# A change to a kernel

A Trainium2 kernel in raw Bass. Each change is traced through the code before it is run; then its result is given, and at the end why.

## The inputs

From the reference program:

~~~python
D_MODEL = 1024
BATCH = 1
SEQ = 512
DEPTH = 1
CTX_LEN = 256
GRID_W = 64
ROPE_THETA = 10000.0
NORM_EPS = 1e-6
Q_BLOCK = 128
A_HEADS = 4
A_HEAD_DIM = 64
A_WIDTH = A_HEADS * 2 * A_HEAD_DIM
B_HEADS = 8
B_NOPE = 64
B_ROPE = 32
B_VDIM = 64
B_Q_RANK = 256
B_KV_RANK = 128
B_WIDTH = B_HEADS * B_VDIM
MIX_WIDTH = A_WIDTH + B_WIDTH
IN_WIDTH = 3 * A_WIDTH + B_Q_RANK + B_KV_RANK + B_ROPE
SPLIT_POINTS = (A_WIDTH, 2 * A_WIDTH, 3 * A_WIDTH, 3 * A_WIDTH + B_Q_RANK,
                3 * A_WIDTH + B_Q_RANK + B_KV_RANK)
FFN_HIDDEN = -(-8 * D_MODEL // (3 * 256)) * 256
DEPTH_2 = 2
HEAD_DIM = 64
A_HEADS_2 = 8
A_KV_HEADS = 2
NB_KH_MAX = 8
NB_KW = 16
C_HEADS = 16
C_KV_HEADS = 2
C_WINDOW = 128
D_FF = 2816
CONV_W = 3
LN_EPS = 1e-5
RMS_EPS = 1e-6
NEG = -1e30
DN_ALPHA = (2 * DEPTH_2) ** 0.25
DN_BETA = (8 * DEPTH_2) ** -0.25
N_EVEN = (DEPTH_2 + 1) // 2
N_ODD = DEPTH_2 // 2
A_Q = A_HEADS_2 * HEAD_DIM
A_KV = A_KV_HEADS * HEAD_DIM
B_W = B_HEADS * HEAD_DIM
def setup_inputs(seed=0):
    out = dict(first_inputs(seed))
    for name, value in second_inputs(seed + 1).items():
        if name != "x":
            out[name + "_2"] = value
    return out
def setup_inputs(seed=0):
    import zlib
    import numpy as np
    out = dict(_drawn_inputs(seed))
    spreads = {}
    factors = {'b_ada': 4.52,
     'q_a_norm': 8.0,
     'kv_a_norm': 8.0,
     'w_q_up': 2.722,
     'diff_lambda': 4.334,
     'diff_subln': 6.333,
     'ctx_2': 5.414,
     'ada_b_2': 5.933,
     'ev_q_gain_2': 8.0,
     'ev_k_gain_2': 8.0,
     'ev_rpb_2': 8.0,
     'od_sink_2': 8.0,
     'ffn_conv_b_2': 8.0}
    for name, (base, spread) in spreads.items():
        noise = np.random.default_rng([zlib.crc32(name.encode()), seed]).standard_normal(out[name].shape)
        drawn = base * np.exp(spread * noise) if base else spread * noise
        out[name] = __import__('jax').numpy.asarray(drawn.astype(out[name].dtype))
    for name, factor in factors.items():
        out[name] = (out[name] * factor).astype(out[name].dtype)
    return out
~~~

## The kernel

This version passes the check below. Parts that the changes do not touch are left out, as marked.

~~~python
import math
from contextlib import ExitStack
import numpy as np
import concourse.bass as bass
from concourse import mybir
F32 = mybir.dt.float32
F32R = mybir.dt.float32r
ALU = mybir.AluOpType
ACT = mybir.ActivationFunctionType
AX = mybir.AxisListType
P = 128
D = 1024
# ... lines 13 to 18 left out
LAT, CTX, ALL = (2, 3, 4, 5), (0, 1), (0, 1, 2, 3, 4, 5)
# ... lines 20 to 41 left out
        self.sem, self.unit, self.n, self.at, self.counting = sem, unit, 0, {}, True
    def up(self, key=0):
        self.n += self.unit
        self.at[key] = self.n
        return self.sem, self.unit
# ... lines 47 to 77 left out
class Kit:
    def __init__(self, nc, t, out, ctx):
        self.t, self.out = t, out
        def sb(name, n, dt=F32, st=ctx):
            return st.enter_context(nc.sbuf_tensor(name, [P, n], dt))
# ... lines 83 to 87 left out
        for L in (1, 2):
# ... lines 89 to 91 left out
        self.ACC = sb("ACC", 2048)
# ... lines 93 to 98 left out
        self.CS = sb("CS", 32)
        self.SM = sb("SM", 256)
        self.NLT = sb("NLT", 4)
        self.PS = ctx.enter_context(nc.psum_tensor("PS", [P, 8, 512], F32))
        self.att, self.split_att, self.ff = [], [], []
        for L in range(3):
# ... lines 105 to 156 left out
        self.dv_row = sig("dv_row")
# ... lines 158 to 161 left out
        self.dv_mod = sig("dv_mod")
# ... lines 163 to 217 left out
        self.ident, self.ones = self.con("ident"), self.con("ones")
        self.bank = {}
    def cols(self, name, i=0, n=None):
        a, b = CC[name]
        return self.COLS[:, a + i:(a + i + n) if n else b]
# ... lines 223 to 228 left out
    def mod(self, layer, vec, which):
        i = (layer * 8 + vec * 4 + which) * 8
        return self.MOD[:, i:i + 8]
    def ps(self, key):
        return self.PS[:, self.bank.get(key, 0), :]
# ... lines 234 to 236 left out
    def part(self, j, u):
        if j:
            return self.reg(0, 7168 + 2048 * u, 9216 + 2048 * u, 2)
        return self.ring(0, u + 1, 2, 1024)
# ... lines 241 to 267 left out
    def reg(self, L, a, b, c=None):
# ... lines 269 to 285 left out
    def halves(self, L):
        F, out = self.ff[L], []
        for part in ("HH", "HL"):
            out.append([(F[part] if gi == 0 else F[part + "c"])[:, 0:8 * len(tts) * P].rearrange("p (c t) -> p c t", c=8)
# ... lines 290 to 325 left out
    def scores(self, name, n):
        b = 2 * (n % 2) if name == "B" else self.ring_bank(n)
        return self.PS[:, b:b + 2, :].rearrange("p b n -> p (b n)")
    def turned_banks(self, name):
        return 4 if name == "B" else 6
    def result(self, name, q):
        return self.ps(("out", name, q))[:, 0:P] if name == "B" else self.PS[:, self.result_bank(name, q), 384:512]
# ... lines 333 to 343 left out
PROJ = [
    [("k", 512, 512, ALL), ("b", 1792, 160, CTX), ("b", 1536, 416, LAT), ("q", 0, 512, LAT), ("v", 1024, 512, ALL)],
    [("kva", 512, 256, ALL), ("qa", 0, 512, ALL), ("kb", 1280, 512, ALL), ("qb", 768, 512, ALL), ("vb", 1792, 512, ALL)],
    [("kva", 1024, 256, LAT + CTX), ("q2", 0, 512, LAT), ("q2", 512, 512, LAT)],
# ... lines 348 to 355 left out
WOUT_TT = [LAT, LAT + CTX, LAT]
CHUNKS = [WIDE, NARROW, WIDE]
PLAN = [ffn_plan(c) for c in CHUNKS]
GROUPS = [[(0, LAT)], [(0, LAT), (1, CTX)], [(0, LAT)]]
# ... lines 360 to 384 left out
def sync_program(k, e, w):
# ... lines 386 to 452 left out
    for j in range(2):
        for u in range(4):
            if (j, u) == (1, 3):
                first(0)
            e.dma_start(k.part(j, u), wk(t["w_ada"], 2 * u, 2, 1024 * j, 1024)).then_inc(*k.part_in[4 * j + u].up())
# ... lines 458 to 468 left out
    for L in (1, 2):
# ... lines 470 to 479 left out
def tensor_program(k, e, w):
    PS, ident, ones = k.PS, k.ident, k.ones
    rot = {"set": list(range(8)), "n": 0}
    freed = [[] for _ in range(8)]
    def take(key):
        b = rot["set"][rot["n"] % len(rot["set"])]
        rot["n"] += 1
        k.bank[key] = b
        for s in freed[b]:
            w.wait_ge(*s)
        return b
    def ada(first, last):
        for i in range(first, last):
# ... lines 493 to 495 left out
            for v in vecs(i):
                a = k.ACC[:, v * 1024:(v + 1) * 1024]
                w.wait_ge(*k.con_in())
                if j in (2, 5):
                    for h in range(2):
                        b = take(("ada", i, v, h))
                        w.wait_ge(*k.dv_ada((i, 7, v)))
                        m = e.matmul(PS[:, b, :], ones, a[:, h * 512:(h + 1) * 512], start=True, stop=True)
                        m.then_inc(*k.pe_ada.up((i, v, h) if h == 0 else (i, v)))
                        freed[b] = [k.dv_g((i, v, h))]
                else:
                    b = take(("ada", i, v))
                    w.wait_ge(*k.dv_ada((i, 7, v)))
                    for c in range(8):
                        m = e.matmul(PS[:, b, c:c + 1], a[:, c * P:(c + 1) * P], ones[:, 0:1], start=True, stop=True)
                    m.then_inc(*k.pe_ada.up((i, v)))
                    freed[b] = [k.dv_mod((layer, v, j))]
# ... lines 513 to 516 left out
    def turn_x(L, vec, tts, cs=range(8)):
        w.wait_ge(*k.con_in())
        for c in cs:
            b = take(("xt", L, vec, c))
            for i, tt in enumerate(tts):
                w.wait_ge(*k.x_ready(L, tt))
                m = e.transpose(PS[:, b, i * P:(i + 1) * P], k.x(tt)[:, c * P:(c + 1) * P], ident)
            m.then_inc(*k.pe_xt.up((L, vec, c)))
            freed[b] = [k.dv_ht((L, vec, c)) if c % 2 else k.ac_ht((L, vec, c))]
# ... lines 526 to 537 left out
    def turn(L, u, kind, tt):
        base = scratch(L, u)
        if kind == "b":
            if tt >= 2:
                w.wait_ge(*k.ac_plain((L, u, "cq")))
                b = take(("cq", u))
                for i in range(2):
                    m = e.transpose(PS[:, b, i * P:(i + 1) * P], k.X[:, base + i * P:base + (i + 1) * P], ident)
                m.then_inc(*k.pe_turn.up(("cq", u)))
                freed[b] = [k.dv_turned(("cq", u))]
            w.wait_ge(*k.ac_plain((L, u, "ckv")))
            b = take(("turn", L, u))
            e.transpose(PS[:, b, 0:P], k.X[:, base + 512:base + 640], ident).then_inc(*k.pe_turn.up((L, u)))
            freed[b] = [k.dv_turned((L, u))]
            return
        w.wait_ge(*tile_done(k, L, u, kind, tt))
        b = take(("turn", L, u))
        for i in range(1 if kind == "kva" else 4):
            m = e.transpose(PS[:, b, i * P:(i + 1) * P], k.X[:, base + i * P:base + (i + 1) * P], ident)
        m.then_inc(*k.pe_turn.up((L, u)))
        freed[b] = [k.dv_turned((L, u)) if turned_by_dve(L, u) else k.ac_turned((L, u))]
    def project(L):
        have, late = set(), []
        hh, hl = k.ht(L)
        for pi, (kind, c0, n, tts) in enumerate(PROJ[L]):
            parts = [[x.rearrange("p (a b) -> p a b", a=4) for x in k.weights(L, h, n)] for h in range(2)]
            pairs = unit_pairs(L, pi)
            for pair in pairs:
                vec = int(pair[0][3] < 2)
                if vec not in have:
                    have.add(vec)
                    turn_x(L, vec, CTX if vec else LAT, range(5, 8) if L == 0 and vec else range(8))
                bs = [take(("proj", L, x[0])) for x in pair]
                for h in range(2):
                    wh, wl = parts[h]
                    for b, (u, _, _, tt) in zip(bs, pair):
                        s = slice(tt * P, (tt + 1) * P)
                        for i in range(4):
                            c = 4 * h + i
                            w.wait_ge(*k.dv_plo((L, pi, h, i // 2)))
                            w.wait_ge(*k.ac_hth((L, vec, c)))
                            e.matmul(PS[:, b, 0:n], hh[:, c, s], wh[:, i, :], start=c == 0, stop=False)
                            e.matmul(PS[:, b, 0:n], hh[:, c, s], wl[:, i, :], start=False, stop=False)
                            w.wait_ge(*k.dv_htl((L, vec, c)))
                            m = e.matmul(PS[:, b, 0:n], hl[:, c, s], wh[:, i, :], start=False, stop=c == 7)
                        if h == 1:
                            m.then_inc(*k.pe_proj.up((L, u)))
                            freed[b] = bank_after(L, u, kind, tt)
                    if h == 0:
                        if pair is pairs[-1]:
                            m.then_inc(*k.pe_half.up((L, pi)))
# ... lines 589 to 601 left out
    class Att:
        def __init__(self, name, n_pt):
            self.name, self.n_pt, self.n, self.outs = name, n_pt, 0, 0
            for b in range(6):
                for s in freed[b]:
# ... lines 607 to 617 left out
        def turn(self, i, at, ready):
            T = PS[:, 4:6, :].rearrange("p b n -> p (b n)")
            Pt = k.att[0]["HT"][:, at * 768:(at + 1) * 768]
            for h, a in enumerate((0, 4)):
# ... lines 622 to 625 left out
                for c in range(a, min(6, a + 4)):
                    m = e.transpose(T[:, c * P:(c + 1) * P], Pt[:, c * P:(c + 1) * P], ident)
                m.then_inc(*k.pe_pt.up((self.name, i, h)))
                self.item[("turned", h)] = i
        def out_pair(self, p, n_p, vs):
# ... lines 631 to 633 left out
            for s in freed[b]:
# ... lines 635 to 638 left out
            for c in range(6):
                for j in range(2):
                    o = (n_p + (2 * p + j) % self.n_pt) * 768 + c * P
                    m = e.matmul(PS[64 * j:64 * j + 64, b, 0:P], vs[j](c), k.att[0]["HT"][:, o:o + P],
                                 start=c == 0, stop=c == 5)
            m.then_inc(*k.pe_out.up((self.name, p)))
            freed[b] = [k.ac_out((self.name, p))]
        def close(self):
            for b in range(4):
                freed[b] = [k.ac_exp((self.name, self.n - 1))]
            freed[4] = [k.ac_ptc((self.name, self.item[("turned", 0)]))]
            freed[5] = [k.dv_ptc((self.name, self.item[("turned", 1)]))]
    class PairAtt:
        def __init__(self, name, L, n_p, n_pt):
            self.name, self.n_p, self.n_pt, self.HT = name, n_p, n_pt, k.att[L]["HT"]
        def free(self, b):
            for s in freed[b]:
                w.wait_ge(*s)
        def score_pair(self, p, mms):
# ... lines 658 to 665 left out
            for n in (2 * p, 2 * p + 1):
                for b in range(2):
                    freed[k.ring_bank(n) + b] = [k.ac_exp((self.name, n))]
        def turn(self, i, at, nkt, ready):
            T = PS[:, 6:8, :].rearrange("p b n -> p (b n)")
            Pt = self.HT[:, at * 768:at * 768 + nkt * P]
            for h, a in enumerate(range(0, nkt, 4)):
                w.wait_ge(*ready)
                self.free(6 + h)
                for c in range(a, min(nkt, a + 4)):
                    m = e.transpose(T[:, c * P:(c + 1) * P], Pt[:, c * P:(c + 1) * P], ident)
                m.then_inc(*k.pe_pt.up((self.name, i, h)))
                freed[6 + h] = [k.dv_ptc((self.name, i)) if h else k.ac_ptc((self.name, i))]
# ... lines 679 to 685 left out
        def out_one(self, i, v):
# ... lines 687 to 692 left out
            freed[b] = [k.ac_out((self.name, i))]
        def out_pair(self, p, vs, nkt):
# ... lines 695 to 703 left out
            freed[b] = [k.ac_out((self.name, p))]
# ... lines 705 to 742 left out
    def w_out(L, bg):
        for x in (k.dv_end, k.ac_end, k.pl_end):
            w.wait_ge(*x(("att", L)))
        for i, n in out_order(L):
            tt = WOUT_TT[L][i]
            xh, xl = k.out_parts(L, i)
            b = take(("wo", L, tt, n))
            for c in range(8):
                wh, wl = k.out_weights(L, n, c // 4)
                x = slice(c * P, (c + 1) * P)
                w.wait_ge(*k.ac_xh((L, tt, c // 4)))
                w.wait_ge(*k.dv_wolo((L, n, c // 4, c % 4 // 2)))
                e.matmul(PS[:, b, :], xh[:, x], wh[:, c % 4, :], start=c == 0, stop=False)
                e.matmul(PS[:, b, :], xh[:, x], wl[:, c % 4, :], start=False, stop=False)
                w.wait_ge(*(k.pl_xl if L == 1 else k.dv_xl)((L, tt, c // 4)))
                m = e.matmul(PS[:, b, :], xl[:, x], wh[:, c % 4, :], start=False, stop=c == 7)
            m.then_inc(*k.pe_wout.up((L, tt) if n else (L, tt, 0)))
            freed[b] = [k.dv_yg(("wo", L, tt, n))]
            if n:
                step(bg, 3 if L == 0 else (3, 1, 1, 1, 0, 0)[i])
    def ffn(L, bg):
        F, plan, chunks, groups = k.ff[L], PLAN[L], CHUNKS[L], GROUPS[L]
        HH, HL = k.halves(L)
        for gi, (vec, tts) in enumerate(groups):
            for c in range(8):
                b = take(("fx", L, gi, c))
                for i, tt in enumerate(tts):
                    w.wait_ge(*k.mid_ready(L, tt))
                    m = e.transpose(PS[:, b, i * P:(i + 1) * P], k.x(tt)[:, c * P:(c + 1) * P], ident)
                m.then_inc(*k.pe_xt.up(("f", L, gi, c)))
                freed[b] = [k.dv_y(("fx", L, gi, c)) if c % 2 else k.ac_y(("fx", L, gi, c))]
        def up(pi, gi, wh, wl):
            T = len(groups[gi][1]) * P
            def three(b, j, c, first, last):
                h_, l_ = wh[:, c, j * P:(j + 1) * P], wl[:, c, j * P:(j + 1) * P]
                e.matmul(PS[:, b, 0:T], h_, HH[gi][:, c, :], start=first, stop=False)
                e.matmul(PS[:, b, 0:T], h_, HL[gi][:, c, :], start=False, stop=False)
                return e.matmul(PS[:, b, 0:T], l_, HH[gi][:, c, :], start=False, stop=last)
            if pi == 0:
                bs = [take(("up", L, pi, gi, j)) for j in range(2)]
                for c in range(8):
                    w.wait_ge(*k.dv_lo(("fx", L, gi, c)))
                    w.wait_ge(*k.dv_wlo((L, pi, c // 4)))
                    for j in range(2):
                        m = three(bs[j], j, c, c == 0, c == 7)
                        if c == 7:
                            m.then_inc(*k.pe_up.up((L, pi, gi, j)))
            else:
                bs = []
                for j in range(2):
                    bs.append(take(("up", L, pi, gi, j)))
                    for c in range(8):
                        w.wait_ge(*k.dv_wlo((L, pi, c // 4)))
                        m = three(bs[j], j, c, c == 0, c == 7)
                    m.then_inc(*k.pe_up.up((L, pi, gi, j)))
            if L == 0:
                freed[bs[0]], freed[bs[1]] = [k.ac_y((L, pi, gi))], [k.dv_y((L, pi, gi))]
            else:
                freed[bs[0]], freed[bs[1]] = [k.dv_y((L, pi, gi, 0))], [k.dv_y((L, pi, gi, 1))]
        def down(pi, gi, tt, b, c, n, us):
# ... lines 803 to 805 left out
            s = slice((tt - groups[gi][1][0]) * P, (tt - groups[gi][1][0] + 1) * P)
            for i in range(n):
# ... lines 808 to 810 left out
                e.matmul(PS[:, b, :], ah, wh[:, i, :], start=first, stop=False)
                e.matmul(PS[:, b, :], ah, wl[:, i, :], start=False, stop=False)
                m = e.matmul(PS[:, b, :], al, wh[:, i, :], start=False, stop=last)
            return m
        ups = [pi for pi, q in enumerate(plan) if q[0] == "up"]
        for pi, q in enumerate(plan):
# ... lines 817 to 825 left out
            if g < len(chunks) - 1:
                if c == 0:
                    bs = {tt: take(("down", L, g, h, tt)) for _, tts in groups for tt in tts}
                for gi, (vec, tts) in enumerate(groups):
                    for tt in tts:
                        m = down(pi, gi, tt, bs[tt], c, n, us)
                        if c + n == len(us):
                            m.then_inc(*k.pe_down.up((L, g, h, tt)))
                            freed[bs[tt]] = [k.dv_yg((L, g, h, tt))]
                        elif (gi, tt) == (len(groups) - 1, tts[-1]):
                            m.then_inc(*k.pe_down.up((L, pi)))
            elif h == 1:
                for gi, (vec, tts) in enumerate(groups):
                    for tt in tts:
                        for hh in range(2):
                            b = take(("down", L, g, hh, tt))
                            m = down(pi - 1 + hh, gi, tt, b, 0, n, us)
                            m.then_inc(*k.pe_down.up((L, g, hh, tt)))
                            freed[b] = [k.dv_yg((L, g, hh, tt))]
            step(bg, 2)
        step(bg, 100)
    def rows(j):
        w.wait_ge(*k.ac_cs())
# ... lines 849 to 855 stand in the diff
            if (j, kk) == (0, 1):
                m.then_inc(*k.pe_shift.up("first"))
    def columns(j):
        b = take(("shift", j))
# ... lines 860 to 866 stand in the diff
    for j in range(2):
        freed[row_banks[j][0]], freed[row_banks[j][1]] = [k.ac_row(j)], [k.dv_row(j)]
    rows(0)
    b = rot["n"]
    rot["n"] += 1
    turn_x(0, 1, CTX, range(5))
    after_turns, rot["n"] = rot["n"], b
    columns(0)
    rot["n"] = after_turns
    rows(1)
    columns(1)
    project(0)
    scores_ready(0)
    rot["set"], rot["n"] = [6, 7], 0
    bg = ada(1, 4)
    a = PairAtt("A", 0, 6, 2)
    QT, KT, V = k.reg(0, 0, 2048, 4), k.reg(0, 2048, 5120, 4), k.reg(0, 5120, 8192, 6)
    for i in range(16):
        h, tt = i // 4, LAT[i % 4]
        a.score_pair(i, [full_mm(QT[64 * s:64 * s + 64, h, (tt - 2) * P:(tt - 1) * P], KT[64 * s:64 * s + 64, h, :])
                         for s in range(2)])
        if i >= 3:
            a.out_one(i - 3, lambda c, h=(i - 3) // 4: V[:, c, h * P:(h + 1) * P])
        if i >= 2:
# ... lines 891 to 897 left out
    rot["set"], rot["n"] = list(range(8)), 0
    CQT, CKVT, _ = k.latents()
    todo = []
    def turn_up(g, i, kind):
# ... lines 902 to 904 left out
        b = take(("turn", "up", n))
        o = (n % 3) * 640
        for h in range(4):
            m = e.transpose(PS[0:96, b, h * P:(h + 1) * P], k.X[:, o + 96 * h:o + 96 * h + 96], ident)
        m.then_inc(*k.pe_turn.up(("up", n)))
        freed[b] = [k.dv_turned(("up", n)) if n % 2 else k.ac_turned(("up", n))]
    def turn_cat(tt):
        w.wait_ge(*k.dv_sub(("cat", tt)))
        b = take(("cat", tt))
        for i in range(4):
            m = e.transpose(PS[:, b, i * P:(i + 1) * P], k.x(tt)[:, i * P:(i + 1) * P], ident)
        m.then_inc(*k.pe_turn.up(("cat", tt)))
        freed[b] = [k.ac_cat(tt)]
    w.wait_ge(*k.dv_turned((0, 11)))
    for g in range(2):
        wq, wkv = k.ring(0, 2 + 2 * g, 2, 384), k.ring(0, 3 + 2 * g, 1, 512)
        for i in range(10):
            n = 10 * g + i
            tt = LAT[i] if i < 4 else ALL[i - 4]
            if i < 4:
                w.wait_ge(*k.ring_in[2 + 2 * g](("qup", g)))
                b = take(("proj", "up", n))
                for c in range(2):
                    m = e.matmul(PS[:, b, 0:384], CQT[:, c, (tt - 2) * P:(tt - 1) * P], wq[:, c, :], start=c == 0, stop=c == 1)
                m.then_inc(*k.pe_proj.up(("qup", g, tt)))
            else:
                w.wait_ge(*k.ring_in[3 + 2 * g](("kvup", g)))
                b = take(("proj", "up", n))
                e.matmul(PS[:, b, :], CKVT[:, tt * P:(tt + 1) * P], wkv[:, 0, :], start=True,
                         stop=True).then_inc(*k.pe_proj.up(("kvup", g, tt)))
            freed[b] = [k.ac_plain(("up", n))]
            if n == 0:
                for x in LAT:
# ... lines 938 to 944 left out
    rot["set"], rot["n"] = [6, 7], 0
# ... lines 946 to 950 left out
    for g in range(2):
        QB, KB, VB = b_views(k, g)
        for hp in range(2):
            for tt in LAT:
# ... lines 955 to 958 left out
    rot["set"], rot["n"] = list(range(8)), 0
# ... lines 960 to 965 left out
    for L in (1, 2):
        project(L)
        rot["set"], rot["n"] = [6, 7], 0
# ... lines 969 to 972 left out
        rot["set"], rot["n"] = list(range(8)), 0
# ... lines 974 to 987 left out
def scratch_free(k, L, u):
    spilled = [k.spilled[tt](L) for tt in (ALL if L == 1 else LAT)] if L else []
    if L == 0:
# ... lines 991 to 994 left out
        return [k.pe_turn((0, u - 4))] + ([k.pl_kr((0, u - 4))] if UNITS[0][u - 4][2:] in [("b", tt) for tt in LAT] else [])
# ... lines 996 to 1018 left out
def turned_to(k, L, u):
    _, pi, kind, tt = UNITS[L][u]
    at, lat = slice(tt * P, (tt + 1) * P), slice((tt - 2) * P, (tt - 1) * P)
# ... lines 1022 to 1039 left out
def layer1_items(k):
# ... lines 1041 to 1043 left out
    for part in range(2):
        for hp in range(4):
            for tt in ALL:
                mm, vs = [], []
                for h in ((hp, hp + 4) if part == 0 else (2 * hp, 2 * hp + 1)):
                    s, c = (h // 4, h % 4) if part == 0 else (h % 2, h // 2)
                    q = (QA if part == 0 else QB)[64 * s:64 * s + 64, c, tt * P:(tt + 1) * P]
                    kt = KA[64 * s:64 * s + 64, :] if part == 0 else KB[64 * s:64 * s + 64, c, :]
                    mm.append([(0, 512, q, kt[:, 0:512]), (512, 256, q, kt[:, 512:768])] if tt >= 2 else
                              [(0, 256, q, kt[:, 0:256])])
                    if part == 0:
# ... lines 1055 to 1058 left out
                out.append({"mm": mm, "v": vs, "nk": nk, "nkt": nk // P, "tt": tt, "col": 4 * part + hp,
                            "bias": [2 * hp, 2 * hp + 1] if part and tt >= 2 else None})
    return out
def layer2_items(k):
    QA, KA, VA = k.reg(2, 0, 4096, 8), k.reg(2, 4096, 4864), k.reg(2, 4864, 5632, 6)
    out = []
    for hp in range(8):
        for tt in LAT:
# ... lines 1067 to 1080 left out
def layer0_items(k):
    out = []
    for g in range(2):
        QB, KB, VB = b_views(k, g)
        for hp in range(2):
            for tt in LAT:
# ... lines 1087 to 1119 left out
def vector_program(k, e, w):
    PS, X = k.PS, k.X
    def ada(first, last):
        for i in range(first, last):
            layer, j, _ = ADA[i]
            for c in range(8):
                raw = k.ADAW[:, c % 2 * 1024:(c % 2 + 1) * 1024]
                for v in vecs(i):
                    a, col = k.ACC[:, v * 1024:(v + 1) * 1024], (16 if layer else 0) + v * 8 + c
                    w.wait_ge(*k.ada_landed(i, c))
                    w.wait_ge(*k.ac_cs())
                    if c == 0:
                        if ada_before(i, v) is not None:
                            w.wait_ge(*k.pe_ada((ada_before(i, v), v)))
                        e.tensor_scalar(a, raw, k.CS[:, col:col + 1], None, ALU.mult).then_inc(*k.dv_ada.up((i, c, v)))
                    else:
                        w.wait_ge(*k.dv_ada((i, c - 1, v)))
                        e.scalar_tensor_tensor(out=a, in0=raw, scalar=k.CS[:, col:col + 1], in1=a, op0=ALU.mult,
                                               op1=ALU.add).then_inc(*k.dv_ada.up((i, c, v)))
# ... lines 1139 to 1141 left out
            for v in vecs(i):
                if j in (2, 5):
                    w.wait_ge(*k.gate_in[2 * v + (j == 5)](layer))
                    for h in range(2):
                        g = k.gate(v, j)[:, h * 512:(h + 1) * 512]
                        w.wait_ge(*k.pe_ada((i, v, 0) if h == 0 else (i, v)))
                        e.tensor_tensor(g, g, k.ps(("ada", i, v, h)), ALU.add).then_inc(*k.dv_g.up((i, v, h)))
                else:
                    w.wait_ge(*k.pe_ada((i, v)))
                    e.scalar_tensor_tensor(out=k.mod(layer, v, {0: 0, 1: 1, 3: 2, 4: 3}[j]), in0=k.ps(("ada", i, v))[:, 0:8],
                                           scalar=1.0 if j in (1, 4) else 0.0, in1=k.cols("ba", layer * 48 + j * 8, 8),
                                           op0=ALU.add, op1=ALU.add).then_inc(*k.dv_mod.up((layer, v, j)))
# ... lines 1154 to 1157 left out
    def variance(key, ss, a, inv, eps):
        e.tensor_scalar(a, ss, inv, eps, ALU.mult, ALU.add).then_inc(*k.dv_var.up(key))
# ... lines 1160 to 1162 left out
    def turn_x(L, vec, tts):
        off, n = tts[0] * P, len(tts) * P
        sh, sc = k.mod(L, vec, 0), k.mod(L, vec, 1)
        hh, hl = k.ht(L)
        def low(c):
            w.wait_ge(*k.ac_hth((L, vec, c)))
            e.tensor_tensor(hl[:, c, off:off + n], k.turn_place(L, c, n), hh[:, c, off:off + n].bitcast(F32),
                            ALU.subtract).then_inc(*k.dv_htl.up((L, vec, c)))
        for c in range(8):
            if c % 2:
                w.wait_ge(*k.pe_xt((L, vec, c)))
                w.wait_ge(*k.dv_mod((L, vec, 0)))
                w.wait_ge(*k.dv_mod((L, vec, 1)))
                if c >= 4:
                    w.wait_ge(*k.dv_htl((L, vec, c - 4)))
                elif vec != int(L != 2):
                    w.wait_ge(*k.dv_htl((L, 1 - vec, c + 4)))
                e.tensor_scalar(k.turn_place(L, c, n), k.ps(("xt", L, vec, c))[:, 0:n], sc[:, c:c + 1], sh[:, c:c + 1],
                                ALU.mult, ALU.add).then_inc(*k.dv_ht.up((L, vec, c)))
            if c >= 2:
                low(c - 2)
        low(6)
        low(7)
# ... lines 1186 to 1205 left out
    def head_norm(L, u, src, n, gain, base, width, dst, perm):
# ... lines 1207 to 1210 left out
        e.tensor_reduce(ss, heads(sq, n), AX.X, ALU.add).then_inc(*k.dv_sum.up(key))
# ... lines 1212 to 1245 left out
        ps, base = k.ps(("proj", L, u)), scratch(L, u)
# ... lines 1247 to 1293 left out
    def project(L):
# ... lines 1295 to 1299 left out
        for pi in range(len(PROJ[L])):
            pairs = unit_pairs(L, pi)
            for pair in pairs:
                vec = int(pair[0][3] < 2)
                if vec not in have:
                    have.add(vec)
                    turn_x(L, vec, CTX if vec else LAT)
# ... lines 1307 to 1321 left out
    def lowest(s, table, start, out):
        return e.tensor_tensor_reduce(out=s, in0=s, in1=table, scale=-1.0, scalar=start, op0=ALU.add, op1=ALU.min, accum_out=out)
# ... lines 1324 to 1331 left out
    def mix(i):
# ... lines 1333 to 1341 left out
        e.scalar_tensor_tensor(out=pa, in0=pb, scalar=rho, in1=pa, op0=ALU.mult, op1=ALU.add).then_inc(*k.dv_p.up(("A", i)))
    def pt_tail(name, L, n, nkt, n_p, n_pt):
# ... lines 1344 to 1349 left out
        e.tensor_copy(k.att[L]["HT"][:, o + 512:o + nkt * P], PS[:, k.turned_banks(name) + 1, 0:nkt * P - 512]).then_inc(*k.dv_ptc.up((name, n)))
    def out_weights_low(L, n, h, i):
        hi, lo = k.out_weights(L, n, h)
        x = slice(2 * i, 2 * i + 2)
# ... lines 1354 to 1404 left out
    def layer_norm(stage, L, tt, ready):
# ... lines 1406 to 1424 left out
        if tt == last_tile(L):
            w.wait_ge(*k.dv_sub(key))
            w.wait_ge(*k.lg_in[1]((stage, L)))
            e.tensor_tensor(x, x, lg[:, 1024:2048], ALU.add).then_inc(*k.dv_ln.up(key))
# ... lines 1429 to 1440 left out
    def w_out(L, bg):
# ... lines 1442 to 1447 left out
        def low(i):
            xh, xl = k.out_parts(L, i)
            tt = WOUT_TT[L][i]
            for h in range(2):
                x = slice(h * 512, h * 512 + 512)
# ... lines 1453 to 1463 left out
        for i, tt in enumerate(WOUT_TT[L]):
            for n in range(2):
# ... lines 1466 to 1474 left out
                if L:
# ... lines 1476 to 1478 left out
                    e.scalar_tensor_tensor(out=k.x(tt)[:, n * 512:(n + 1) * 512], in0=old, scalar=ALPHA, in1=y, op0=ALU.mult,
                                           op1=ALU.add).then_inc(*k.dv_x.up(("wo", L, tt, n)))
# ... lines 1481 to 1487 left out
    def ffn(L, bg):
# ... lines 1489 to 1492 left out
        at = {x: i for i, x in enumerate(order)}
        def split_up(pi):
# ... lines 1495 to 1499 left out
            for i, x in enumerate((slice(0, half), slice(half, a * b))):
                w.wait_ge(*k.ac_whi((L, pi, i)))
                e.tensor_tensor(lo[:, x], raw[:, x], hi[:, x].bitcast(F32), ALU.subtract).then_inc(*k.dv_wlo.up((L, pi, i)))
        def residual(g, h, tt):
# ... lines 1504 to 1520 left out
            if L > 0 and g == 0:
                e.scalar_tensor_tensor(out=xs, in0=xs, scalar=ALPHA, in1=y, op0=ALU.mult,
                                       op1=ALU.add).then_inc(*k.dv_x.up((L, g, h, tt)))
            else:
                w.wait_ge(*x_added(k, L, g - 1, h, tt))
                e.tensor_tensor(xs, xs, y, ALU.add).then_inc(*k.dv_x.up((L, g, h, tt)))
# ... lines 1527 to 1536 left out
        for gi, (vec, tts) in enumerate(groups):
            T = len(tts) * P
            sh, sc = k.mod(L, vec, 2), k.mod(L, vec, 3)
# ... lines 1540 to 1546 left out
            for c in range(8):
                if c % 2:
                    y = F["TMP"][:, c % 4 * 512:c % 4 * 512 + T]
                    w.wait_ge(*k.pe_xt(("f", L, gi, c)))
                    w.wait_ge(*k.dv_mod((L, vec, 3)))
                    w.wait_ge(*k.dv_mod((L, vec, 4)))
# ... lines 1553 to 1556 left out
                    e.tensor_scalar(y, k.ps(("fx", L, gi, c))[:, 0:T], sc[:, c:c + 1], sh[:, c:c + 1], ALU.mult,
                                    ALU.add).then_inc(*k.dv_y.up(("fx", L, gi, c)))
# ... lines 1559 to 1563 left out
        for pi, q in enumerate(plan):
# ... lines 1565 to 1569 left out
            if q[0] == "up":
                i = ups.index(pi)
                for gi, (vec, tts) in enumerate(groups):
                    T = len(tts) * P
                    ps = [k.ps(("up", L, pi, gi, j)) for j in range(2)]
# ... lines 1575 to 1580 left out
                    else:
                        z = y[1]
                        for j in range(2):
                            ch = (L - 1) * 132 + j * 22 + q[2]
                            w.wait_ge(*k.ac_y((L, pi, gi, j)))
                            e.scalar_tensor_tensor(out=y[j][:, 1:T], in0=ps[j][:, 0:T - 1], scalar=k.cols("cw", ch, 1),
                                                   in1=y[j][:, 1:T], op0=ALU.mult, op1=ALU.add).then_inc(*k.dv_conv.up((L, pi, gi, j)))
                            w.wait_ge(*k.dv_conv((L, pi, gi, j)))
                            e.scalar_tensor_tensor(out=y[j][:, 0:T - 1], in0=ps[j][:, 1:T], scalar=k.cols("cw", ch + 88, 1),
                                                   in1=y[j][:, 0:T - 1], op0=ALU.mult, op1=ALU.add).then_inc(*k.dv_y.up((L, pi, gi, j)))
# ... lines 1591 to 1603 left out
                        for tt in tts:
                            residual(g, 0, tt)
                            if late is not None:
                                after(late)
                            residual(g, 1, tt)
                            late = tt
                    after(late)
            step(bg, 2)
        step(bg, 100)
    for tt in ALL:
        rms(("x", tt), tt, [])
    LT, lt, lam4 = k.reg(0, 0, 128), k.small("lam", 0, 0, 2), k.rows("lam").rearrange("p (a c b) -> p a c b", a=2, c=2)
    w.wait_ge(*k.row_in())
    e.tensor_tensor(heads(LT, 2), lam4[:, :, 0, :], lam4[:, :, 1, :], ALU.mult).then_inc(*k.dv_sum.up("lam"))
    w.wait_ge(*k.dv_sum("lam"))
    e.tensor_reduce(lt, heads(LT, 2), AX.X, ALU.add).then_inc(*k.dv_lam.up("sum"))
# ... lines 1620 to 1626 stand in the diff
                                   op0=ALU.add, op1=ALU.add).then_inc(*k.dv_mod.up((0, v, j)))
        if j == 0:
            split(0, 0, 0)
    w.wait_ge(*k.ac_lam())
    e.tensor_tensor(k.NLT[:, 0:1], lt[:, 1:2], lt[:, 0:1], ALU.subtract).then_inc(*k.dv_lam.up("diff"))
    w.wait_ge(*k.dv_lam("diff"))
    e.tensor_scalar(k.NLT[:, 0:1], k.NLT[:, 0:1], -LAM_INIT, None, ALU.add).then_inc(*k.dv_lam.up("neg"))
    e.tensor_scalar(k.NLT[:, 1:2], k.cols("sub"), 1.0 - LAM_INIT, None, ALU.mult).then_inc(*k.dv_lam.up("sub"))
    project(0)
    w.wait_ge(*k.dv_lam("neg"))
    def a_tail(i):
        w.wait_ge(*k.pe_pt(("A", i, 1)))
        if i >= 2:
            w.wait_ge(*k.pe_out(("A", i - 2)))
        o = (6 + i % 2) * 768
        e.tensor_copy(k.att[0]["HT"][:, o + 512:o + 768], PS[:, 7, 0:256]).then_inc(*k.dv_ptc.up(("A", i)))
    w.wait_ge(*k.pe_proj((0, UNITS[0][-1][0])))
    bg = ada(1, 4)
    for i in range(18):
        if i < 16:
# ... lines 1647 to 1658 left out
    for i, tt in enumerate(LAT):
        w.wait_ge(*k.ac_sq(("cat", i)))
        e.tensor_reduce(ss[:, 4 * i:4 * i + 4], heads(X[:, 512 * i:512 * i + 512], 4), AX.X,
                        ALU.add).then_inc(*k.dv_sum.up(("cat", i)))
# ... lines 1663 to 1666 left out
    for i, tt in enumerate(LAT):
# ... lines 1668 to 1677 left out
            e.tensor_scalar(QB[:, :, i * P:(i + 1) * P], src, S_B, None, ALU.mult).then_inc(*k.dv_turned.up(("up", n)))
        else:
            e.tensor_copy(KB[:, :, (i - 4) * P:(i - 3) * P], src).then_inc(*k.dv_turned.up(("up", n)))
    w.wait_ge(*k.pe_end("A"))
    for g in range(2):
        for i in range(10):
            n = 10 * g + i
            o, tt = n % 3 * 640, LAT[i] if i < 4 else ALL[i - 4]
# ... lines 1686 to 1694 left out
                e.tensor_copy(ov[:, :, 0:64], ps[:, :, 0:64]).then_inc(*k.dv_bank.up(("up", n)))
# ... lines 1696 to 1703 left out
    for L in (1, 2):
# ... lines 1705 to 1716 left out
def scalar_program(k, e, w):
    t, PS, X = k.t, k.PS, k.X
# ... lines 1719 to 1735 left out
    def turn_x(L, vec, tts):
        off, n = tts[0] * P, len(tts) * P
        sh, sc = k.mod(L, vec, 0), k.mod(L, vec, 1)
        hh, _ = k.ht(L)
        def high(c):
            w.wait_ge(*(k.dv_ht((L, vec, c)) if c % 2 else k.ac_ht((L, vec, c))))
            copy(hh[:, c, off:off + n], k.turn_place(L, c, n)).then_inc(*k.ac_hth.up((L, vec, c)))
        for c in range(8):
            if c % 2 == 0:
                w.wait_ge(*k.pe_xt((L, vec, c)))
                w.wait_ge(*k.dv_mod((L, vec, 0)))
                w.wait_ge(*k.dv_mod((L, vec, 1)))
                if c >= 4:
                    w.wait_ge(*k.dv_htl((L, vec, c - 4)))
                elif vec != int(L != 2):
                    w.wait_ge(*k.dv_htl((L, 1 - vec, c + 4)))
                e.activation(k.turn_place(L, c, n), k.ps(("xt", L, vec, c))[:, 0:n], ACT.Identity, bias=sh[:, c:c + 1],
                             scale=sc[:, c:c + 1]).then_inc(*k.ac_ht.up((L, vec, c)))
            if c >= 2:
                high(c - 2)
        high(6)
        high(7)
    def split(L, pi, h):
# ... lines 1759 to 1764 left out
        for i, x in enumerate((slice(0, 2 * n), slice(2 * n, 4 * n))):
# ... lines 1766 to 1781 left out
        ps, base = k.ps(("proj", L, u)), 0 if kind in ("v", "vb") else scratch(L, u)
# ... lines 1783 to 1815 left out
    def project(L):
        have, late = set(), []
        if L == 0:
            have.add(1)
            turn_x(0, 1, CTX)
        split(L, 0, 1)
        for pi in range(len(PROJ[L])):
            pairs = unit_pairs(L, pi)
            for pair in pairs:
                vec = int(pair[0][3] < 2)
                if vec not in have:
                    have.add(vec)
                    turn_x(L, vec, CTX if vec else LAT)
# ... lines 1829 to 1841 left out
    def power(name, L, n, nk, at, sign=1.0):
# ... lines 1843 to 1845 left out
    def out_weights_high(L, n, h, i):
        hi, _ = k.out_weights(L, n, h)
        x = slice(2 * i, 2 * i + 2)
# ... lines 1849 to 1852 left out
    def pairs(name, L):
        items = items_of(k, L)
        n_p, n_pt = (5, 3) if L == 0 else (4, 4)
        def pt_head(n):
# ... lines 1857 to 1860 left out
            copy(k.att[L]["HT"][:, o:o + width], PS[:, k.turned_banks(name), 0:width]).then_inc(*k.ac_ptc.up((name, n)))
# ... lines 1862 to 1902 left out
    def w_out(L):
# ... lines 1904 to 1909 left out
        def high(i):
# ... lines 1911 to 1914 left out
            for h in range(2):
                x = slice(h * 512, h * 512 + 512)
# ... lines 1917 to 1930 left out
    def ffn(L):
        F, plan, chunks, groups = k.ff[L], PLAN[L], CHUNKS[L], GROUPS[L]
        HH, _ = k.halves(L)
        ups = ups_of(L)
        def split_up(pi):
# ... lines 1936 to 1942 left out
            for i, x in enumerate((slice(0, half), slice(half, a * b))):
                copy(hi[:, x], raw[:, x]).then_inc(*k.ac_whi.up((L, pi, i)))
        split_up(0)
        for gi, (vec, tts) in enumerate(groups):
# ... lines 1947 to 1953 left out
            for c in range(8):
                if c % 2 == 0:
                    w.wait_ge(*k.pe_xt(("f", L, gi, c)))
                    w.wait_ge(*k.dv_mod((L, vec, 3)))
                    w.wait_ge(*k.dv_mod((L, vec, 4)))
# ... lines 1959 to 1968 left out
        for pi, q in enumerate(plan):
# ... lines 1970 to 1973 left out
            if q[0] == "up":
                i = ups.index(pi)
                us = chunks[q[1]]
                for gi, (vec, tts) in enumerate(groups):
                    T = len(tts) * P
                    y = [F["TMP"][:, tmp_place(L, i, gi, j) * 512:tmp_place(L, i, gi, j) * 512 + T] for j in range(2)]
                    for j in range(1 if L == 0 else 2):
                        w.wait_ge(*k.pe_up((L, pi, gi, j)))
                        w.wait_ge(*tmp_free(k, L, i, gi, j))
                        ps = k.ps(("up", L, pi, gi, j))[:, 0:T]
                        if L == 0:
                            e.activation(y[0], ps, ACT.Silu).then_inc(*k.ac_y.up((L, pi, gi)))
                        else:
                            ch = j * 22 + q[2]
                            w.wait_ge(*k.col_in())
                            e.activation(y[j], ps, ACT.Identity, bias=k.cols("cb", (L - 1) * 44 + ch, 1),
                                         scale=k.cols("cw", (L - 1) * 132 + 44 + ch, 1)).then_inc(*k.ac_y.up((L, pi, gi, j)))
# ... lines 1991 to 2008 left out
    e.dma_start(k.COLS[:, :], t["cols"]).then_inc(*k.col_in.up())
# ... lines 2010 to 2016 left out
    e.activation(k.CS[:, :], k.cols("c", 0, 32), ACT.Silu).then_inc(*k.ac_cs.up())
# ... lines 2018 to 2023 left out
    for j in range(2):
        w.wait_ge(*k.pe_shift((j, 0)))
        copy(k.ACC[0:2, j * 1024:j * 1024 + 512], k.ps(("row", j, 0))[0:2, :]).then_inc(*k.ac_row.up(j))
# ... lines 2027 to 2029 left out
    def a_head(i):
# ... lines 2031 to 2034 left out
        copy(k.att[0]["HT"][:, o:o + 512], PS[:, 6, :]).then_inc(*k.ac_ptc.up(("A", i)))
# ... lines 2036 to 2098 left out
    for L in (1, 2):
# ... lines 2100 to 2112 left out
def gpsimd_program(k, e, w):
# ... lines 2114 to 2133 left out
    def projected(L, u, kind, tt):
# ... lines 2135 to 2140 left out
        if kind in ("k", "q"):
            e.tensor_tensor(at(0, 512), at(512, 512), at(1024, 512), ALU.add).then_inc(*k.pl_rope.up((L, u)))
        elif kind == "b":
            e.tensor_tensor(k.latents()[2][:, tt, :], at(1024, 32), at(1088, 32), ALU.add).then_inc(*k.pl_kr.up((L, u)))
        elif kind in ("qa", "q2"):
            o1, o2 = (2048, 2560) if kind == "qa" else (512, 1024)
            e.tensor_tensor(at(0, 512).rearrange("p (j s d) -> p s j d", s=2, j=4),
                            at(o1, 512).rearrange("p (s j d) -> p s j d", s=2, j=4),
                            at(o2, 512).rearrange("p (s j d) -> p s j d", s=2, j=4), ALU.add).then_inc(*k.pl_rope.up((L, u)))
        else:
            o1, o2 = (512, 640) if L == 1 else (128, 256)
            e.tensor_tensor(at(0, 128), at(o1, 128), at(o2, 128), ALU.add).then_inc(*k.pl_rope.up((L, u)))
# ... lines 2153 to 2169 left out
        at = k.ln_gain(stage, L)
# ... lines 2171 to 2176 left out
    def layer_norm(stage, L, tt):
# ... lines 2178 to 2182 left out
        e.tensor_tensor(x, x, k.ln_gain(stage, L)[:, 1024:2048], ALU.add).then_inc(*k.pl_x.up((stage, L, tt)))
    def w_out(L, blocks):
# ... lines 2185 to 2189 left out
        for i, tt in enumerate(WOUT_TT[L]):
            if L:
                w.wait_ge(*k.spilled[tt](L) if tt in LAT or L == 1 else k.spilled[tt](1))
# ... lines 2193 to 2219 left out
        for i, tt in enumerate(LAT):
            y = [k.reg(0, 13568 + 512 * ((2 * i + n) % 4), 14080 + 512 * ((2 * i + n) % 4)) for n in range(2)]
            w.wait_ge(*k.old_in[tt](("wo", 0)))
            for n in range(2):
                w.wait_ge(*k.dv_yg(("wo", 0, tt, n)))
                e.tensor_tensor(k.x(tt)[:, n * 512:(n + 1) * 512], old[i][:, n * 512:(n + 1) * 512], y[n],
                                ALU.add).then_inc(*k.pl_x.up(("wo", 0, tt, n)))
# ... lines 2227 to 2230 left out
    def ffn(L):
        F, plan, chunks, groups = k.ff[L], PLAN[L], CHUNKS[L], GROUPS[L]
        ups, at = ups_of(L), {x: i for i, x in enumerate(residuals(L))}
# ... lines 2234 to 2248 left out
        def residual(g, h, tt):
# ... lines 2250 to 2257 left out
            e.tensor_tensor(xs, xs, F["YS"][:, r % n_ys * 512:(r % n_ys + 1) * 512], ALU.add).then_inc(*k.pl_x.up((L, g, h, tt)))
# ... lines 2259 to 2300 left out
    for n in range(20):
        o, i = n % 3 * 640, n % 10
        ov = heads(X[:, o:o + 384], 4)
        if i < 4:
            w.wait_ge(*k.dv_rope(("up", n)))
            e.tensor_tensor(ov[:, :, 64:96], heads(X[:, o + 384:o + 512], 4), heads(X[:, o + 512:o + 640], 4),
                            ALU.add).then_inc(*k.pl_rope.up(("up", n)))
        else:
            w.wait_ge(*(k.pe_turn(("up", n - 3)) if n >= 3 else k.dv_sum(("cat", 3))))
            e.tensor_copy(ov[:, :, 64:96], bc_mid(KR[:, i - 4, :], 4)).then_inc(*k.pl_kr.up(("up", n)))
# ... lines 2311 to 2316 left out
    for L in (1, 2):
# ... lines 2318 to 2363 left out
def constants():
# ... lines 2365 to 2373 left out
    row, col = (tok // 64).astype(np.float32), (tok % 64).astype(np.float32)
# ... lines 2375 to 2403 left out
def kernel(**inputs):
# ... lines 2405 to 2410 left out
    cols = np.concatenate(
# ... lines 2412 to 2443 left out
~~~

## The check

Each version is built for the chip and then run in the instruction-level simulator with its race detector on. The run must end, and the outputs must be finite and agree with the reference within bounds. A version can fail by a data race, a semaphore race, a deadlock, NaN or inf, wrong values, a read of memory that it has not written, or a refusal by the build. The simulator fills memory that was never written with NaN and refuses most reads of bytes that still belong to an earlier tile. The race detector takes semaphore waits and drains, with what follows from them, as order. Queue order serves between TensorE's matmuls and transposes, except in the row-tile case below; on another engine it does not order a compute instruction's write after an earlier compute instruction's read, whatever the distance. It also counts as data races, when nothing orders them, two engines on one PSUM bank and 32-partition quadrant, reads included; two matmuls from different row tiles of one tiling mode into one bank and quadrant; and two Pool instructions in which different Q7 cores both read or both write the same 16 partitions, the cores being counted from each operand's start partition. A wait on an engine's compute instruction covers its earlier compute instructions. Most reads of SBUF or PSUM bytes last written under another tensor's name are refused, padding included.

## Change 1, to the kernel above

~~~diff
--- before.py
+++ after.py
@@ -849,7 +849,7 @@
         for kk in range(8):
             w.wait_ge(*k.part_in[4 * j + kk // 2]())
             for h in range(2):
-                m = e.matmul(PS[0:2, row_banks[j][h], :], k.CS[:, kk:kk + 9:8], k.part(j, kk // 2)[:, kk % 2, h * 512:(h + 1) * 512],
+                m = e.matmul(PS[64 * h:64 * h + 2, row_banks[j][h], :], k.CS[:, kk:kk + 9:8], k.part(j, kk // 2)[:, kk % 2, h * 512:(h + 1) * 512],
                              start=kk == 0, stop=kk == 7)
                 if kk == 7:
                     m.then_inc(*k.pe_shift.up((j, h)))
@@ -860,7 +860,8 @@
         w.wait_ge(*k.con_in())
         for c in range(8):
             w.wait_ge(*(k.dv_row(j) if c >= 4 else k.ac_row(j)))
-            m = e.transpose(PS[:, b, 2 * c:2 * c + 2], k.ACC[0:2, j * 1024 + c * P:j * 1024 + (c + 1) * P], ident[0:2, 0:2])
+            r = slice(64, 66) if c >= 4 else slice(0, 2)
+            m = e.transpose(PS[:, b, 2 * c:2 * c + 2], k.ACC[r, j * 1024 + c * P:j * 1024 + (c + 1) * P], ident[r, r])
         m.then_inc(*k.pe_shift.up(("columns", j)))
         freed[b] = [k.dv_mod((0, 0, j))]
     row_banks = [[take(("row", j, h)) for h in range(2)] for j in range(2)]
@@ -1620,7 +1621,7 @@
     w.wait_ge(*k.col_in())
     for j in range(2):
         w.wait_ge(*k.pe_shift((j, 1)))
-        e.tensor_copy(k.ACC[0:2, j * 1024 + 512:j * 1024 + 1024], k.ps(("row", j, 1))[0:2, :]).then_inc(*k.dv_row.up(j))
+        e.tensor_copy(k.ACC[64:66, j * 1024 + 512:j * 1024 + 1024], k.ps(("row", j, 1))[64:66, :]).then_inc(*k.dv_row.up(j))
         w.wait_ge(*k.pe_shift(("columns", j)))
         for v in (1, 0):
             e.scalar_tensor_tensor(out=k.mod(0, v, j), in0=k.ps(("shift", j))[:, v:16:2], scalar=float(j), in1=k.cols("ba", 8 * j, 8),
~~~

### Trace

1. Hunks, in order.
- H1, `rows(j)`: the matmul output for h=1 moves from PSUM partitions 0:2 to 64:66 of bank `row_banks[j][1]`; h=0 stays at 0:2.
- H2, `columns(j)`: for c>=4 the transpose reads `k.ACC[64:66, ...]` and `ident[64:66, 64:66]`; the output stays `PS[:, b, 2c:2c+2]` in bank `("shift", j)`; `pe_shift`, `ac_row`, `dv_row` are unchanged.
- H3, vector program: the copy reads `ps(("row", j, 1))[64:66]` and writes `ACC[64:66, j*1024+512 : j*1024+1024]`.

2. H1 banks. `row_banks` takes four banks from `range(8)`; with `rot["n"]` at 0 these are [[0,1],[2,3]]. `rows(0)`: kk=0 writes bank 0 partitions 0:2 and bank 1 partitions 64:66, both with `start`; kk=7 stops both. Do the two groups clear each other's bits? They lie in different banks, so `first_mm` of one leaves the other alone.

3. H1 legality. lhsT `CS[:, kk:kk+9:8]` is [128,2], rhs is [128,512], so K=128, M=2. An output starting at partition 64 is column tile 64. The Trainium skill, "TensorE: Matmul & The Clock Gate", states that the tile's row comes from the operands' SBUF start partition and its column from the output's PSUM start partition, at 0/32/64/96. Row 0, column 64 fits. Both matmuls are row tile 0, so queue order serves.

4. H3. `pe_shift((j, 1))` is raised by the kk=7, h=1 matmul, which completes partitions 64:66, the ones the copy reads. ScalarE reads bank `row_banks[j][0]`, a different bank. The copy has one input, with input and output both starting at 64. j=0 writes ACC columns 512:1024, j=1 columns 1536:2048, inside the 2048 of ACC. Does a later ACC write overtake the transposes' read? `ada(1, 4)` at c==0 writes all 128 partitions on VectorE, after that engine waited on `pe_shift(("columns", j))`, raised by the last transpose. That wait closes it.

5. H2 data. c=0..3 read columns j*1024+0..511 of partitions 0:2, written by ScalarE and waited through `ac_row(j)`. c=4..7 read columns j*1024+512..1023 of partitions 64:66, written by H3 and waited through `dv_row(j)`. `ident[64:66, 64:66]` is a 2×2 diagonal block and starts on the same partition as the data. The lines that build `ident` are left out. Writers and readers match, and the arithmetic equals the old one.

6. H2 bank. After `row_banks`, n=4; `b = 4`, n=5; `turn_x` takes banks 5,6,7,0,1; n is set back to 4, so `columns(0)` takes bank 4 and `columns(1)` later takes bank 10 % 8 = 2. The `take` waits on `freed[2] = ac_row(1)`. All eight transposes of a call go to one bank: c=0 columns 0:2, c=3 columns 6:8, c=4 columns 8:10, c=7 columns 14:16, each on all 128 partitions, hence all four quadrants.

7. H2 row tiles. K=2 for every transpose. c=0..3 start at SBUF partition 0, row tile 0; c=4..7 now start at partition 64, row tile 64, with the same tile shape. Are c=3 and c=4 ordered? The Trainium skill, "PSUM — Partial Sum Buffer", warns that different row tiles must not access one bank at once, that software has to synchronise them, and that such a pair raised the collision error or gave wrong sums. The check excludes queue order across row tiles, so only a semaphore chain can order them.

8. The chain for j=0. The only wait before c=4 is `dv_row(0)`. The DVE copy behind it waited on `col_in` and `pe_shift((0, 1))`, the last matmul of `rows(0)`, which precedes `turn_x` and all of `columns(0)` in the TensorE stream. It covers nothing from c=0..3. The transposes c=0..6 carry no `then_inc`: `m.then_inc(*k.pe_shift.up(("columns", j)))` sits outside the loop, on c=7 alone. No engine can therefore observe c=3 complete before c=4 issues, and the loop holds no drain. c=3 (row tile 0) and c=4 (row tile 64) write bank 4, same quadrants, unordered; disjoint columns do not help, since the rule goes by bank and quadrant.

9. j=1 repeats the pattern in bank 2: `dv_row(1)` covers `rows(1)` and `columns(0)`, not c=0..3 of `columns(1)`.

10. Waits and counts. No increment or wait was added or removed, so semaphore values stay and no cycle appears. No allocation grows.

11. Weighing. Steps 2 to 5 leave operands legal by the stated tile rule and every read with a writer; a builder check on a transpose from partition 64 is not visible and is only possible. The fault of step 8 is present on every schedule and is met in `columns(0)`, early in the run. The forecast is a data race between the row-tile-0 and row-tile-64 transposes into bank 4.

Verdict before the run: it fails with a data race (chance of passing: 10 in 100).

### Result

The version failed with a data race.

~~~text
PsumBankConflict: PSUM bank conflict (core 0): PE WRITE(PS) and the earlier PE WRITE(PS) both use PSUM bank 4, partitions 0-31, and nothing orders them: the earlier instruction is PE instruction #30 and engine PE is only synchronized with PE instructions through #16. PSUM collision: two Tensor Engine matmuls from different row tiles (stationary operands at SBUF partitions 0 and 64, tiling mode 32x128) write the same PSUM bank quadrant (partitions 0-127 and 0-127) without ordering. The PE array runs different row tiles of one tiling mode concurrently; on trn2 this is NRT error 1004 (PSUM_COLLISION) at 4 or more fp32 columns per matmul and silently wrong sums at 1-2 columns.
Prior Instruction I-10229 :  PE Matmult out=[dt.float32@PS_set+2054:[[4096, 128], [1, 2]]] in=[dt.float32@CON_set:[[1280, 2], [1, 2]], dt.float32@ACC_set+384:[[2048, 2], [1, 128]]] start_tensor_calc=True stop_tensor_calc=True is_transpose=True tile_size=(32, 128) tile_position=(0, 0) 
Current Instruction I-10230 :  PE Matmult out=[dt.float32@PS_set+2056:[[4096, 128], [1, 2]]] in=[dt.float32@CON_set+81984:[[1280, 2], [1, 2]], dt.float32@ACC_set+131584:[[2048, 2], [1, 128]]] start_tensor_calc=True stop_tensor_calc=True is_transpose=True tile_size=(32, 128) tile_position=(64, 0) 
~~~

## Trying a fix

Steps 7 and 8 found this fault: instruction #30 is c=3 at row tile 0, the current one c=4 at row tile 64, both writing bank 4. A repair must make c=4 wait for c=3's completion; one place in `columns` serves both j, bank 2 included.

~~~diff
--- before.py
+++ after.py
@@ -861,6 +861,10 @@
         for c in range(8):
             w.wait_ge(*(k.dv_row(j) if c >= 4 else k.ac_row(j)))
+            if c == 4:
+                w.wait_ge(*k.pe_shift(("low", j)))
             r = slice(64, 66) if c >= 4 else slice(0, 2)
             m = e.transpose(PS[:, b, 2 * c:2 * c + 2], k.ACC[r, j * 1024 + c * P:j * 1024 + (c + 1) * P], ident[r, r])
+            if c == 3:
+                m.then_inc(*k.pe_shift.up(("low", j)))
         m.then_inc(*k.pe_shift.up(("columns", j)))
         freed[b] = [k.dv_mod((0, 0, j))]
~~~

The wait on c=3's increment covers c=0..2 too, so every row-tile-64 transpose follows every row-tile-0 one in its bank. The new key raises `pe_shift` by one per j, and later targets are taken from `up`, so they move along. c=3 never waits for c=4, so no cycle arises. The risks are left-out handling of the counts or of a wait on the own engine, and a second fault behind the first; both look small. Chance of passing: 88 in 100.

The patched version passed the check.

The run confirms that one PE wait per `columns` call ends the reported conflict, though the patched version was not run on a chip. It cures the fault: c=4 to 7 start only after c=3 completes. It keeps every line of the change and gives up only the overlap between the two row tiles. "A repair must make c=4 wait" is too strong: a separate PSUM bank for each row tile would also do.

## Why change 1 failed

The rule comes from the check, the message and the Trainium skill, "PSUM — Partial Sum Buffer": two row tiles of one tiling mode that write one bank and quadrant need synchronisation, which queue order does not give. In the original kernel all eight transposes were row tile 0, so queue order protected them.

A chip is exposed too: message and skill agree on silently wrong sums at 1-2 columns per matmul; this kernel on a chip is not run.

The trace in hindsight. Steps 7 and 8 decided it. Step 8 holds. Step 7 holds except for "only a semaphore chain can order them": the check takes a drain as order too, and step 8 found none in the loop. Step 2's `rot["n"]` at 0 is printed where `rot` is defined, and rested only on no left-out line changing it before `row_banks`; the reported bank agrees with it and with step 6. Step 5 rested on the unseen `ident`; the patched version keeps `ident[r, r]` and its outputs agree with the reference. Step 11's doubt about the builder is settled: the transpose from partition 64 built and reached the simulator. Step 9's repeat in bank 2 was not reached by the failing run; the patched version orders j=1 by the same lines and passes.

To carry over. When a change moves the SBUF start partition of some matmul or transpose operands with small K, check whether instructions of two row tiles of one tiling mode now write one PSUM bank and quadrant. If so, for example give them separate banks, or find a semaphore chain from the earlier tile's completion, or a drain, between them, since TensorE queue order does not serve there.
